# Two transformer layers with masked attention, squared-ReLU feed-forward and layer norms

A Trainium2 kernel in Tile, and a series of changes to it. Each change is traced through the code, then its result is given.

The kernel runs two transformer layers over 256 tokens of width 1024; the residual stream lives in two `[P, D]` buffers, `xtok[0]` and `xtok[1]`. The code first builds a plan: each `op` names an engine, a closure and the `(buffer, key)` pairs that it reads and writes, and takes the last writers of those pairs, and for a write also their readers since, as its `preds`. Matrix products run on TensorE, most of them from high and low `F32R` parts, and accumulate in PSUM banks tagged "tp" and "acc"; VectorE and ScalarE do softmax, normalisation and the squared ReLU, and GpSimd takes the power for the inverse deviation. A `Buf` whose tag is in `PLACES` sits at a fixed place in an arena, and its views `t`, `raw`, `bits` and `half` are separate tensors that `alloc_sbuf_tensor_at` puts on the same bytes. The token buffers are filled by `load_x`, updated by `combine` and `ln_half`, and finished by `ln_half` and `ln_last`, which store the output.

## The inputs

The reference program's inputs, by name, type and shape:

~~~text
x: float32 [1, 256, 1024]
moba_w_qkv: float32 [1, 1024, 3072]
moba_w_o: float32 [1, 1024, 1024]
dil_w_qkv: float32 [1, 1024, 2304]
dil_w_o: float32 [1, 768, 1024]
mlp_w_in: float32 [2, 1024, 4096]
mlp_w_out: float32 [2, 4096, 1024]
ln_mix_g: float32 [2, 1024]
ln_mix_b: float32 [2, 1024]
ln_mlp_g: float32 [2, 1024]
ln_mlp_b: float32 [2, 1024]
~~~

## The kernel

This version passes the check below. Parts that the changes do not touch are left out, as marked.

~~~python
from contextlib import ExitStack
import concourse.bass as bass
import concourse.tile as tile
from concourse import mybir
from concourse._compat import with_exitstack
F32 = mybir.dt.float32
F32R = mybir.dt.float32r
BF16 = mybir.dt.bfloat16
AF = mybir.ActivationFunctionType
ALU = mybir.AluOpType
P = 128
S = 256
D = 1024
KT = D // P
DFF = 4096
NH0 = 16
NH1 = 12
HD = 64
NG = 3
DEPTH = 2
ALPHA = (2.0 * DEPTH) ** 0.25
EPS = 1e-5
SCALE = HD ** -0.5
NEG = -1.0e30
HUGE = 3.0e38
NCH = DFF // 512
NX = (1, 1)
TAIL = (6, 4, 6, 6)
ADD_ENG = "DVE"
ORDER0 = "qk-0 qk-1 x-0 v-0 s-0 x-1 qk-2 o-0 s-1 g-0 qk-3 o-1 s-2 b-0 s-3 v-1 t-2 p-3"
HEAD1 = '00'
STEPS = (
# ... lines 33 to 35 left out
DUO_CUT = 3
FIRST_WIDE = False
X0_ACT = False
SCALE_ACT = (False, True)
Y_DMA = ("", "")
MIX = "fdfd"
SQUARES = ("A" * 16,) * 2
def kinds_of(i):
    at = {int(x[-1], 16): {"m": "S", "n": "D"}.get(x[0], x[0]) for x in STEPS[i].split() if x[0] in "oOsSDmn"}
    return [at[p] for p in range(DFF // 256)]
ORDER1 = "qk-0 qk-1 s-0 s-1 gb-0 v-01 qk-2 p-0 v-10 v-11 s-2 p-3"
HEADS1 = (0, 4, 8, 1, 5, 9, 2, 6, 10, 3, 7, 11)
OTAGS = {"o": "acc", "p": "tp", "t": "tp"}
HOMES = (("ta", "ta"), ("pt0", "pt1"))
NTA = 6
NW = 36
NFIRST = 6
HELD, HELD_ON = 3, 2
BEHIND = {(0, 2): 64, (1, 0): 384, (1, 2): 1}
STAGE_PARTS = (
# ... lines 56 to 60 left out
WARM = (512,) * 6 + (384,)
AHEAD = {'turn': (1.0, 4.0), 'head': (0.5, 0.5), 'score': (3.0, 2.5, 3.0, 3.0, 3.0, 3.0, 3.0), 'prob': (-1.0, 5.0, -1.0, -1.0, -1.0, -1.0), 'weigh': 0.0, 'square': -1.0}
BEGIN = {"SP": 0.74, "DVE": 0.86, "ACT": 0.76, "POOL": 1.2, "PE": 0.78}
LAT = 0.14
LATS = {("DVE", "DVE"): 0.12, ("DVE", "POOL"): 0.2}
PE_OUT, PE_IN = 0.25, 0.4
PE_COLD = 5.3
ISSUE, FETCH = 0.47, 1.27
BURST = 18.0
RATES = ((2.4, 380e3), (3.0, 270e3), (4.6, 235e3), (5.5, 120e3), (BURST, 390e3), (1e9, 400e3))
LANDED = (0.55, 4.0)
POOL_FETCH = 3.5
def latency(p, q):
    if p.eng == "SP" or p.xfer and p.eng == "POOL":
        return LANDED[p.end > BURST]
    if p.eng == "PE":
        return 0.0 if q.eng == "PE" else PE_OUT
    return PE_IN if q.eng == "PE" else LATS.get((p.eng, q.eng), LAT)
def landed(o, t, bus):
    t = max(t + (POOL_FETCH if o.eng == "POOL" else FETCH), bus)
    nbytes = o.xfer
    return t + nbytes / next(rate for until, rate in RATES if t < until)
class Buf:
    def __init__(self, pool, shape, dtype, tag, name):
# ... lines 85 to 94 left out
        self.halves = {}
    def half(self, i, dtype):
        if (i, dtype) not in self.halves:
            self.halves[i, dtype] = self.pool.at([P, 512], dtype, self.tag, self.place, f"{self.name}_{i}_{dtype.name}", 2048 * i)
        return self.halves[i, dtype]
    @property
    def raw(self):
        if self.plain is None:
            self.plain = self.pool.at(self.shape, F32, self.tag, self.place, self.name + "_raw")
        return self.plain
    @property
    def bits(self):
        if "bits" not in self.halves:
            self.halves["bits"] = self.pool.at(self.shape, F32R, self.tag, self.place, self.name + "_bits")
        return self.halves["bits"]
    @property
    def t(self):
        if self.real is None and self.tag in PLACES:
            self.real = self.pool.at(self.shape, self.dtype, self.tag, self.place, self.name)
        if self.real is None:
            self.real = self.pool.tile(self.shape, self.dtype, tag=self.tag, name=self.name)
        return self.real
class Op:
    __slots__ = ("n", "eng", "cost", "fn", "preds", "succs", "bufs", "due", "wait", "ready", "end", "xfer", "early", "ahead")
class Plan:
    def __init__(self):
# ... lines 121 to 125 left out
    def buf(self, pool, shape, dtype, tag, cap, name):
# ... lines 127 to 133 left out
        return b
    def op(self, eng, cost, fn, reads=(), writes=(), xfer=0.0, early=0.0, ahead=0.0):
        o = Op()
        o.n, o.eng, o.cost, o.fn, o.xfer = len(self.ops), eng, cost, fn, xfer
        o.early, o.ahead = early, ahead
        o.preds, o.succs, o.bufs = set(), [], set()
        for group, is_write in ((reads, False), (writes, True)):
            for item in group:
                b, key = item if isinstance(item, tuple) else (item, None)
                o.bufs.add(b)
                for k, st in b.state.items():
                    if key is None or k is None or k == key:
                        if st[0] is not None:
                            o.preds.add(st[0])
                        if is_write:
                            o.preds.update(st[1])
                st = b.state.setdefault(key, [None, []])
                if is_write:
                    if key is None:
                        b.state = {None: [o, []]}
                    else:
                        st[0], st[1] = o, []
                else:
                    st[1].append(o)
        o.preds.discard(o)
        for p in o.preds:
            p.succs.append(o)
        for b in o.bufs:
            b.left += 1
            b.ops.append(o)
        self.ops.append(o)
        return o
# ... lines 166 to 283 left out
ARENA = ("w",)
PLACES = {
# ... lines 286 to 288 left out
AREA = 168576
SHIFTS = {
# ... lines 291 to 318 left out
LOOSE = ("tp", "w", "ta")
WINDOW = 1
BANKS = ("tp", "acc")
REUSE = ("tp", "ta")
GB_AT = "ndb"
MASK_AT = "ndb"
CELLS = [("q0hi", 1), ("q0lo", 1), ("q1hi", 1), ("q1lo", 1)] + [("pt0", 2), ("pt1", 2)] * 2
BIG = [("ahi", 3), ("alo", 3)] * 2
LAYOUT = (
    "xs0 xs1 ahi alo ropet q0hi q0lo q1hi q1lo pt0 pt1 ident"
).split()
LAST_SPANS = (
# ... lines 331 to 333 left out
PATIENT = {'DVE': 0.1, 'ACT': 0.1}
IDLE = 0.6
# ... lines 336 to 358 left out
):
# ... lines 360 to 363 left out
    nc.alloc_sbuf_tensor("arena", [P, AREA // 4], F32)
    base = nc.sbuf_base - AREA
    sb = ctx.enter_context(tc.tile_pool(name="sb", bufs=1))
    ps_pool = ctx.enter_context(tc.tile_pool(name="ps", bufs=1, space=bass.MemoryType.PSUM))
    class Bufs:
        def __init__(self, pl, bufs):
            self.pl, self.bufs = pl, bufs
        def tile(self, shape, dtype, tag, name):
            return self.pl.tile(shape, dtype, tag=tag, name=name, bufs=self.bufs)
        def at(self, shape, dtype, tag, place, name, past=0):
            first, size = PLACES[tag]
            return nc.alloc_sbuf_tensor_at(name, shape, dtype, offset=base + first + size * place + past).ap()
    def mk(shape, dt, tag, bufs, space=None):
        uid[0] += 1
        return plan.buf(Bufs(space or sb, bufs), shape, dt, tag, bufs, f"{tag}_{uid[0]}")
    def psum(tag):
        return mk([P, 512], F32, tag, 4, ps_pool)
    def f32(ap):
        return ap.bitcast(F32)
    def act(n, aps=0, sbuf=False):
        return n / 1200 + (0.093 if sbuf else 0.055) + 0.093 * aps
    def dve(n, aps=0, fast=False):
        return n / (1920 if fast else 960) + 0.07 + 0.06 * aps
    def dma(dst, src, reads=(), writes=(), nbytes=0, eng="SP"):
        queue = nc.sync if eng == "SP" else nc.scalar
        op(eng, ISSUE, lambda: queue.dma_start(dst(), src), reads, writes, xfer=nbytes)
# ... lines 390 to 398 left out
    def mm(out_ap, lhsT, rhs, start, stop):
        nc.tensor.matmul(out_ap, lhsT, rhs, start=start, stop=stop)
    class W:
        pass
    def w_tile():
        t = mk([P, 1024], F32R, "w", NW)
        return t
    def home():
        t = mk([P, 1024], F32, "w", NW)
        return t
    class Half:
        def __init__(self, b, i, names=(None,)):
            self.b, self.i, self.names = b, i, names
            self.keys = [(b, (i, n)) for n in names]
        @property
        def t(self):
            return self.b.t[:, self.i * 512 : self.i * 512 + 512]
        @property
        def bits(self):
            return self.b.bits[:, self.i * 512 : self.i * 512 + 512]
    def load_w(src, n=1024):
# ... lines 420 to 462 left out
        def part(self, j):
            return next(i for i, (c0, c1) in enumerate(self.parts) if c0 <= S + j * P < c1)
# ... lines 465 to 472 left out
            def go():
                x = xs[kt // 4].t[:, kt % 4, :, :]
                x = x.rearrange("p h s -> p (h s)") if len(parts) == 2 else x[:, parts[0], :]
                mm(ps.t[:, side], w.t[:, c], x, start, stop)
# ... lines 477 to 510 left out
    def load_x(m):
        t = mk([P, D], F32, "tok", 2)
        dma(lambda: t.t, x[m * P : (m + 1) * P, :], (), [t], P * D * 4)
        xtok.append(t)
    def load_row(i, src):
        t = home()
        def go():
            for c in (slice(0, 512), slice(512, D)):
                nc.sync.dma_start(t.t[:, c], src[i].partition_broadcast(P)[:, c])
# ... lines 520 to 524 left out
    def load_gb(i):
        return load_row(i, lng), load_row(i, lnb)
    def xk(kt, ms):
        return [(xs[kt // 4], (part, kt, m)) for part in range(2) for m in ms]
    def mm_wstat_wide(tiles):
        def go_hi(ps, w, kt):
            both = xs[kt // 4].t[:, kt % 4, :, :].rearrange("p h s -> p (h s)")
            mm(ps.t, w.hi.t[:, kt * P : (kt + 1) * P], both, kt == 0, False)
        def go_lo(ps, w, kt):
            mm(ps.t[:, S:], w.lo.t[:, kt * P : (kt + 1) * P], xs[kt // 4].t[:, kt % 4, 0, :], False, kt == KT - 1)
# ... lines 535 to 562 left out
    def part(t, c0, n):
        return lambda: t.t[:, c0 : c0 + n]
    class Cells:
        def __init__(self):
            self.small = list(CELLS)
            self.big = list(BIG)
            self.half = []
# ... lines 570 to 594 left out
    def split_to(src, hi, lo, n):
        (t, c0, keys), (h, hc, hk), (l, lc, lk) = src, hi, lo
        split(n, part(t, c0, n), part(h, hc, n), part(l, lc, n), [(t, k) for k in keys], [(h, hk)], [(l, lk)], sbuf=True)
    def spare():
        return mk([P, 512], F32R, "ta", NTA), 0, 0
# ... lines 600 to 638 left out
    def duo_rest(pair, x, dma_sums, y_dma):
# ... lines 640 to 645 left out
        def wide(t, h, l):
            both = [(t, 0), (t, 1)]
            out = both if l is t else [(l, 0), (l, 1)]
            split(1024, lambda: t.raw, lambda: h.t, lambda: l.t, both, [(h, 0), (h, 1)], out, sbuf=True)
            return [(part(h, c, 512), part(l, c, 512), [(h, c // 512), (l, c // 512)]) for c in (0, 512)]
# ... lines 651 to 661 left out
        return w2, w3, w4, w5, w6, w7
    def begins(bank):
        fresh, bank.begun = not bank.begun, True
        return fresh
    def mm_duo(bank, a, w, last):
        ah, al, ak = a
        wh, wl, wk = w
        fresh = begins(bank)
        def go():
            for i, (x, y) in enumerate(((ah, wh), (ah, wl), (al, wh))):
                mm(bank.t, x(), y(), fresh and i == 0, last and i == 2)
        op("PE", 3 * (512 / 2400 + 0.0135), go, ak + wk, [bank])
    def rows_of(ahi, alo, j):
        def get(m):
            t = slice(m * P, (m + 1) * P)
            return (lambda: ahi.t[:, j, t]), (lambda: alo.t[:, j, t]), [(ahi, (j, m)), (alo, (j, m))]
        return get
    def mm_rows(pieces, item, m, behind=()):
        get, w, last = item
        ah, al, ak = get(m)
        fresh = [begins(p[0]) for p in pieces]
        def go():
            a, b = ah(), al()
            for (acc, c0, n), begin in zip(pieces, fresh):
                mm(acc.t[:, :n], a, w.hi.t[:, c0 : c0 + n], begin, False)
                mm(acc.t[:, :n], a, w.lo.t[:, c0 : c0 + n], False, False)
            for acc, c0, n in pieces:
                mm(acc.t[:, :n], b, w.hi.t[:, c0 : c0 + n], False, last)
        op(
            "PE", 3 * sum(p[2] / 2400 + 0.0135 for p in pieces), go,
            [(w.hi, 0), (w.lo, 0), *ak, *behind], [p[0] for p in pieces],
        )
    def tt(n, out_ap, a, b, alu, r, w, eng="DVE", extra=0.0):
        if eng == "DVE":
            op("DVE", dve(n) + extra, lambda: nc.vector.tensor_tensor(out_ap(), a(), b(), op=alu), r, w)
        else:
            op("POOL", n / 480 + 0.17, lambda: nc.gpsimd.tensor_tensor(out_ap(), a(), b(), op=alu), r, w)
    def stt(n, aps, dst, a, s, b, o0, o1, r, w):
        op(
            "DVE", dve(n, aps),
            lambda: nc.vector.scalar_tensor_tensor(dst(), a(), s(), b(), op0=o0, op1=o1), r, w,
        )
    def rotate(xy, ropet):
        def pair(ap):
            return ap.rearrange("p (i s) -> p i s", i=2)
        def table(i):
            return ropet.t[:, i, :].unsqueeze(1).to_broadcast([P, 2, S])
        prods = []
        for half, ps in enumerate(xy):
# ... lines 711 to 721 left out
            for dst, i in ((a, half), (b, 1 - half)) if src is b else ((b, 1 - half), (a, half)):
                tt(512, lambda dst=dst: pair(dst.t), lambda src=src: pair(src.t), lambda i=i: table(i), ALU.mult,
                   [src, ropet], [dst])
            prods.append((a, b))
        (xc, xs_), (ys, yc) = [(p[0], p[1]) for p in prods]
        out = []
        for i, (a, b, alu) in enumerate(((xc, ys, ALU.subtract), (yc, xs_, ALU.add))):
            tt(512, lambda a=a: a.t, lambda a=a: a.t, lambda b=b: b.t, alu, [a, b], [a])
            hi, lo = mk([P, 512], F32R, f"q{i}hi", 1), mk([P, 512], F32R, f"q{i}lo", 1)
            split(512, lambda a=a: a.t, lambda hi=hi: hi.t, lambda lo=lo: lo.t, [a], [hi], [lo], sbuf=True)
            out.append((hi, lo))
        return out
    def proj_wide(ws):
        tiles = [(psum("acc"), w) for w in ws]
        mm_wstat_wide(tiles)
        return [ps for ps, _ in tiles]
# ... lines 738 to 745 left out
    def score(qk, spans, more=None):
        banks = [psum("tp") for _ in range(4)]
        def go():
            off = 0
            for m, keys in spans:
                n = keys.stop - keys.start
                for t in range(3):
                    for i, part in enumerate(qk):
                        for h, ps in enumerate(banks):
                            r = slice(32 * h, 32 * h + 32)
                            mm(
                                ps.t[:, off : off + n], part[t == 2].t[r, m * P : (m + 1) * P],
# ... lines 758 to 770 left out
        def __init__(self, cost, go, reads, writes, after):
            self.cost, self.go, self.reads, self.writes, self.after = cost, go, reads, writes, after
        def with_(self, other):
            def go():
                self.go()
                other.go()
            def after():
                self.after()
                other.after()
            return Visit(self.cost + other.cost, go, self.reads + other.reads, self.writes + other.writes, after)
        def alone(self):
            op("PE", self.cost + 0.3, self.go, self.reads, self.writes, ahead=AHEAD["weigh"])
            self.after()
    def mask_min(n, dst, src, mask, init, accum, r, w):
        op(
            "DVE", n / 960 + 0.076,
            lambda: nc.vector.tensor_tensor_reduce(
                out=dst(), in0=src(), in1=mask(), scale=-SCALE, scalar=init(), op0=ALU.add, op1=ALU.min,
                accum_out=accum(),
            ),
            r, w,
        )
    def exps(n, e, bias, total, r, w):
        op(
            "ACT", act(n, 2, True),
            lambda: nc.scalar.activation(e(), e(), AF.Exp, bias=bias(), scale=-1.0, accum_out=total()), r, w,
        )
    def recip(sm):
        op("DVE", 0.08, lambda: nc.vector.reciprocal(sm.t, sm.t), [sm], [sm])
    def scale_by(n, e, s, r, w, layer):
        if SCALE_ACT[layer]:
            op("ACT", act(n, 1, True), lambda: nc.scalar.activation(e(), e(), AF.Copy, scale=s()), r, w)
        else:
            op("DVE", dve(n, 1, True), lambda: nc.vector.tensor_scalar(e(), e(), s(), None, op0=ALU.mult), r, w)
    def transposes(ps, pairs, r, ahead=None):
        ident = late["ident"]
        def go():
            for c, src in pairs:
                nc.tensor.transpose(ps.t[:, c : c + P].bitcast(F32R), src(), ident.t)
        op("PE", 0.068 * len(pairs), go, list(r) + [ident], [ps], ahead=AHEAD["prob"][turns["prob"]] if ahead is None else ahead)
    halves = (slice(0, P), slice(P, S))
    def copy_out(n, ps, tag):
        t = mk([P, 512], F32, tag, NTA if tag == "ta" else 2)
        op("ACT", act(n), lambda: nc.scalar.activation(t.t[:, :n], ps.t[:, :n], AF.Copy), [ps], [t])
        return t
    def weigh(o, v, vc, pt, n, c0, start, stop):
        for h in range(2):
            c = slice(vc + 64 * h, vc + 64 * h + 64)
            mm(o.t[64 * h : 64 * h + 64, c0 : c0 + n], v.t[:, c], pt(h), start, stop)
    def attn_out(o, c0, ahi, alo, j, src, key=None):
        keys = [(j, 0), (j, 1)]
        c = slice(c0, c0 + S)
        view = (lambda ap: ap.rearrange("p (a b c) -> p a b c", a=4, b=4)) if src else (lambda ap: ap)
        split(
            S, (lambda: o.t[:, c].rearrange("p (c b a) -> p a b c", a=4, b=4)) if src else (lambda: o.t[:, c]),
            lambda: view(ahi.t[:, j, :]), lambda: view(alo.t[:, j, :]), [(o, key)],
            [(ahi, k) for k in keys], [(alo, k) for k in keys],
        )
    def pv_causal(pairs, v, cols, ahi, alo, js, tag, homes=("pt0", "pt1")):
        pt0 = []
        for p0, p1, r0, r1 in pairs:
            t0 = psum("tp")
            transposes(
                t0,
                [(h * S, p0[h]) for h in range(2)] + [(h * S + P, lambda h=h, p1=p1: p1[h]()[:, 0:P]) for h in range(2)],
                r0 + r1,
            )
            pt0.append(copy_out(512, t0, homes[0]))
        t1 = psum("tp")
        transposes(
            t1, [((2 * i + h) * P, lambda h=h, p1=x[1]: p1[h]()[:, P:S]) for i, x in enumerate(pairs) for h in range(2)],
            [r for x in pairs for r in x[3]],
        )
        pt1 = copy_out(512, t1, homes[1])
        o = psum(tag)
        def go():
            for i, c in enumerate(cols):
                weigh(o, v[0], c, lambda h: pt0[i].t[:, h * S : (h + 1) * S], S, i * S, True, False)
                weigh(o, v[1], c, lambda h: pt1.t[:, (2 * i + h) * P : (2 * i + h + 1) * P], P, i * S + P, False, True)
        def after():
            for i, j in enumerate(js):
                attn_out(o, i * S, ahi, alo, j, True)
        turns["prob"] += 1
        return Visit(1.28, go, [*v[0].keys, *v[1].keys, *pt0, pt1], [o], after)
    def pv_unit(e, vs, ahi, alo, tag, homes=("pt0", "pt1")):
        r = [k for row in e for t in row for k in t.keys]
        pts = []
        for kb in range(2):
            t = psum("tp")
            transposes(
                t, [(h * S + m * P, lambda h=h, m=m, kb=kb: e[m][h].bits[:, kb * P : (kb + 1) * P])
                    for h in range(2) for m in range(2)], r,
            )
            pts.append(copy_out(512, t, homes[kb]))
        for gi in (1, 2):
            t = psum("tp")
            c0 = P + gi * P
            transposes(
                t, [(h * S + m * P, lambda h=h, m=m, c0=c0: e[m][h].bits[:, c0 : c0 + P])
                    for h in range(2) for m in range(2)], r,
            )
# ... lines 872 to 883 left out
                    )
        def go():
            for gi in range(NG):
                part(gi)
        def after():
            for gi in range(NG):
                attn_out(o[gi // 2], gi % 2 * S, ahi, alo, gi, False)
        turns["prob"] += 1
        return Visit(1.72, go, [k for v, _ in vs for t in v for k in t.keys] + pts, o, after)
    def evac_v(ps, n, b, m):
        v = Half(b, m)
        op("ACT", act(n), lambda: nc.scalar.activation(v.t[:, :n], ps.t[:, :n], AF.Copy), [ps], v.keys)
        return v
    def act_tiles():
        return mk([P, 4, S], F32R, "ahi", 3), mk([P, 4, S], F32R, "alo", 3)
    def ln_stats(st, ns, guarded=False):
        mv = mk([P, 2], F32, "mv", 3)
        rs = mk([P, 2], F32, "rstd", 3)
        op("DVE", 0.24, lambda: nc.vector.bn_aggr(mv.t, st.t[:, :ns, :]), [st], [mv])
        if guarded:
            op("POOL", 0.98, lambda: nc.gpsimd.tensor_tensor(rs.t[:, 1:2], mv.t[:, 1:2], expo.t, op=ALU.pow),
               [mv, expo], [(rs, 1)])
            return mv, rs
        op("DVE", 0.07, lambda: nc.vector.tensor_scalar(rs.t[:, 0:1], mv.t[:, 1:2], EPS, None, op0=ALU.add),
           [mv], [(rs, 0)])
        op("POOL", 0.98, lambda: nc.gpsimd.tensor_tensor(rs.t[:, 1:2], rs.t[:, 0:1], expo.t, op=ALU.pow),
           [(rs, 0), expo], [(rs, 1)])
        return mv, rs
    def guard(st, i):
        op("DVE", 0.07, lambda: nc.vector.tensor_scalar(st.t[:, i, 2:3], st.t[:, i, 2:3], D * EPS, None, op0=ALU.add),
           [(st, i)], [(st, i)])
    def store(z, m, c, key, early, eng="SP"):
        queue = nc.sync if eng == "SP" else nc.scalar
        op(eng, ISSUE, lambda: queue.dma_start(out[m * P : (m + 1) * P, c], z.t[:, c]), [(z, key)], (), early=early)
    def ln_last(left, right, extra, gb, alpha):
        g, b = gb
        z = xtok[1]
        st = mk([P, 4, 6], F32, "bst", 2)
        for bank, c0, n, k in ((right, 512, S, 1), (left, 0, 512, 0)):
            c = slice(c0, c0 + n)
            stt(n, 0, lambda c=c: z.t[:, c], lambda c=c: z.t[:, c], lambda: alpha, lambda bank=bank, n=n: bank.t[:, :n],
                ALU.mult, ALU.add, [(z, k), bank], [(z, k)])
            for i in range(c0 // S, (c0 + n) // S):
                op("DVE", dve(S), lambda i=i: nc.vector.bn_stats(st.t[:, i, :], z.t[:, i * S : (i + 1) * S]),
                   [(z, k)], [(st, i)])
        guard(st, 2)
        op("DVE", dve(S), lambda: nc.vector.bn_stats(st.t[:, 3, :], extra.t[:, :S]), [extra], [(st, 3)])
        mv, rs = ln_stats(st, 4, True)
        for n, keys in ((768, (0, 1)), (S, (2,))):
            c = slice(768, D) if n == S else slice(0, 768)
            src = (lambda: extra.t[:, :S]) if n == S else (lambda c=c: z.t[:, c])
            stt(n, 1, lambda c=c: z.t[:, c], src, lambda: mv.t[:, 0:1], lambda c=c: g.t[:, c], ALU.subtract, ALU.mult,
                [extra if n == S else (z, k) for k in keys] + [mv, g], [(z, k) for k in keys])
        for eng, c0, n, keys, queue in LAST_SPANS:
            c = slice(c0, c0 + n)
            r, w = [(z, k) for k in keys] + [(rs, 1)], [(z, ("out", c0))]
            if eng == "POOL":
                op("ACT", act(n, 1, True), lambda c=c: nc.scalar.activation(z.t[:, c], z.t[:, c], AF.Copy, scale=rs.t[:, 1:2]), r, w)
                op("POOL", 0.1 + n / 320, lambda c=c: nc.gpsimd.tensor_tensor(z.t[:, c], z.t[:, c], b.t[:, c], op=ALU.add), w + [b], w)
            else:
                stt(n, 1, lambda c=c: z.t[:, c], lambda c=c: z.t[:, c], lambda: rs.t[:, 1:2], lambda c=c: b.t[:, c],
                    ALU.mult, ALU.add, r + [b], w)
            store(z, 1, c, ("out", c0), -c0 / 512, queue)
    def ln_half(banks, m, gb, last, ahead, alpha):
        g, b = gb
        z = xtok[m]
        st = mk([P, 4, 6], F32, "bst", 2)
        prev = []
        for n, bank in enumerate(banks):
            c = slice(n * 512, (n + 1) * 512)
            stt(512, 0, lambda c=c: z.t[:, c], lambda c=c: z.t[:, c], lambda: alpha, lambda bank=bank: bank.t,
                ALU.mult, ALU.add, [(z, n), bank] + prev, [(z, n)])
            op("DVE", dve(512), lambda n=n, c=c: nc.vector.bn_stats(st.t[:, n, :], z.t[:, c]), [(z, n)], [(st, n)])
            prev = [(st, n)]
        mv, rs = ln_stats(st, 2)
        for n in range(2):
            c = slice(n * 512, (n + 1) * 512)
            stt(512, 1, lambda c=c: z.t[:, c], lambda c=c: z.t[:, c], lambda: mv.t[:, 0:1], lambda c=c: g.t[:, c],
                ALU.subtract, ALU.mult, [(z, n), mv, g], [(z, n)])
            stt(512, 1, lambda c=c: z.t[:, c], lambda c=c: z.t[:, c], lambda: rs.t[:, 1:2], lambda c=c: b.t[:, c],
                ALU.mult, ALU.add, [(z, n), (rs, 1), b], [(z, n)])
            if last:
                store(z, m, c, n, 8.0 - n)
            else:
                ps = psum("tp")
                transposes(
                    ps, [(j * P, lambda k=n * 4 + j: z.bits[:, k * P : (k + 1) * P]) for j in range(4)], [(z, n)],
                    ahead,
                )
                t = slice(m * P, (m + 1) * P)
                keys = [(n * 4 + j, m) for j in range(4)]
                split(
                    512, lambda ps=ps: ps.t.rearrange("p (j s) -> p j s", j=4), lambda n=n: xs[n].t[:, :, 0, t],
                    lambda n=n: xs[n].t[:, :, 1, t], [ps], [(xs[n], (0, *k)) for k in keys],
                    [(xs[n], (1, *k)) for k in keys],
                )
    def new_acc():
        return [[(psum("acc"), n * 512, 512) for n in range(2)] for _ in range(2)]
    def out_and_ln(acc, items, ntail, gb, last, between, alpha=ALPHA):
        k = len(items) - ntail
        for item in items[:k]:
            for m in range(2):
                mm_rows(acc[m], item, m)
        for m in range(2):
            if last and m == 1:
                left, right = acc[m][0][0], acc[m][1][0]
                extra, c0 = psum("tp"), 512 + S
                z = xtok[1]
                ones = nc.const_aps.tensor
                begun = right.begun
                def claim():
                    op(
                        "PE", 0.11,
                        lambda: mm(extra.t[:, :S], ones(1.0, [P, P], BF16), ones(1.0, [P, S], BF16), True, False), [right], [extra],
                    )
                if begun:
                    claim()
                for n, item in enumerate(items[k:]):
                    mm_rows([(right, 512, S)], item, m)
                    if not n and not begun:
                        claim()
                if begun:
                    stt(S, 0, lambda: extra.t[:, :S], lambda: z.t[:, c0:], lambda: alpha, lambda: right.t[:, S:],
                        ALU.mult, ALU.add, [(z, 1), right], [extra])
                else:
                    op("ACT", act(S, 0, True), lambda: nc.scalar.activation(extra.t[:, :S], z.t[:, c0:], AF.Copy, scale=alpha),
                       [(z, 1)], [extra])
                for item in items[k:]:
                    mm_rows(acc[m][:1], item, m, [right])
                extra.begun = True
                for item in items[k:]:
                    mm_rows([(extra, c0, S)], item, m, [left])
                ln_last(left, right, extra, gb, alpha)
                continue
            for piece in acc[m]:
                for item in items[k:]:
                    mm_rows([piece], item, m)
            if m == 1 and between:
                between()
            ln_half([p[0] for p in acc[m]], m, gb, last, AHEAD["turn"][m], alpha)
    def relu_sq(ps, u, i, eng):
        t, c0, _ = u
        h = part(t, c0 + i * S, S)
        op("ACT", act(S), lambda: nc.scalar.activation(h(), ps.t[:, S:], AF.Copy), [ps], [(t, i)])
        tt(S, h, lambda: ps.t[:, :S], h, ALU.add, [ps, (t, i)], [(t, i)])
        if not i:
            return
        both = [(t, 0), (t, 1)]
        c = part(t, c0, 512)
        if eng == "A":
            op("ACT", act(512, 0, True), lambda: nc.scalar.activation(c(), c(), AF.Relu), both, both)
            op("ACT", act(512, 0, True), lambda: nc.scalar.activation(c(), c(), AF.Square), both, both)
        else:
            stt(512, 0, c, c, lambda: 0.0, c, ALU.max, ALU.mult, both, both)
    def relu_sq_tok(ps, m, ahi, alo):
        r = mk([P, 512], F32, "ta", NTA)
        op("ACT", act(512), lambda: nc.scalar.activation(r.t, ps.t, AF.Relu), [ps], [r])
        op("ACT", act(512, 0, True), lambda: nc.scalar.activation(r.t, r.t, AF.Square), [r], [r])
        pt = psum("tp")
        transposes(pt, [(j * P, lambda j=j: r.bits[:, j * P : (j + 1) * P]) for j in range(4)], [r], AHEAD["square"])
        t = slice(m * P, (m + 1) * P)
        keys = [(j, m) for j in range(4)]
        split(
# ... lines 1047 to 1049 left out
    class Mlp:
        def __init__(self, i, last):
            self.i, self.last = i, last
            self.nx = NX[i]
        def head(self):
            i, nx = self.i, self.nx
            self.ws = [[load_w(win[i][c * 4 + j]) for j in range(4)] for c in range(nx)]
            self.chunks = {c: act_tiles() for c in range(nx)}
            self.half(0)
        def half(self, m):
            ps = [psum("tp") for _ in range(self.nx)]
            for c in range(self.nx):
                mm_xstat(ps[c], self.ws[c], m, 512, "x", AHEAD["head"][m])
            for c in range(self.nx):
                relu_sq_tok(ps[c], m, *self.chunks[c])
        def rest(self, between):
            i, nx, chunks = self.i, self.nx, self.chunks
            self.half(1)
            acc = [[None, None], [None, None]]
            def bank(m, n):
                if acc[m][n] is None:
                    acc[m][n] = (psum("acc"), n * 512, 512)
                return acc[m][n]
# ... lines 1073 to 1091 left out
            def do_first(pairs, tag):
                for _ in firsts(pairs, tag):
                    pass
            def firsts(pairs, tag):
                loads = [load_w(win[i][2 * p + k]) for p in pairs for k in (1, 0)]
                size = 1 if tag == "acc" else len(loads)
                for at in range(0, len(loads), size):
                    tiles = [(psum(tag), w) for w in loads[at : at + size]]
                    mm_wstat_wide(tiles)
                    for k, (ps, _) in enumerate(tiles, at):
                        p, half = pairs[k // 2], k % 2
                        n = {"O": 2, "S": 4, "D": 4}.get(kinds[p], 0)
                        if not half:
                            u = cells.take(F32) if not n else (mk([P, 512], F32, "ta", NTA), 0, 0)
                            homes = [cells.take(F32R, True) for _ in range(n)]
                            taken[p] = homes or [u]
                            held[p] = u, homes
                        relu_sq(ps, held[p][0], half, SQUARES[i][p])
                        if half and n:
                            ready(p)
                    yield
# ... lines 1113 to 1122 left out
            def do_out(p, late):
                for k, get in enumerate(do_pair(p)):
                    final = len(tail) == ntail - 1
                    item = (get, load_w(wout[i][p][:, k * 1024 : k * 1024 + 1024]), final)
                    if late:
                        tail.append(item)
                    else:
                        for m in range(2):
                            mm_rows([bank(m, n) for n in range(2)], item, m)
            heads = {}
            def ahead(p):
# ... lines 1134 to 1138 left out
            def do_duo(p):
                for _ in duos(p):
                    pass
            def duos(p):
                left[0] -= 1
                if not prods:
                    prods.extend(psum("tp") for _ in range(4))
                ahead(p)
                x, w1 = heads[p]
                a11, a12, a22, s1, s2, s3, s4 = do_pair(p)
                w2, w3, w4, w5, w6, w7 = duo_rest(wout[i][p], x, kinds[p] == "D", "%x" % p in Y_DMA[i])
                final = not left[0]
                for k, (b, a, w) in enumerate((
                    (bank(0, 0)[0], a12, w2), (bank(0, 1)[0], s4, w3), (prods[0], a11, w1), (prods[1], s1, w5),
                    (prods[3], s3, w7), (prods[2], s2, w6), (bank(1, 0)[0], a22, w4),
                )):
                    if k == DUO_CUT:
                        yield
                    mm_duo(b, a, w, final and b in prods)
                yield
            def do_mixed(p, q):
                a, b = firsts((p,), "acc"), duos(q)
                for x in MIX:
                    next(a if x == "f" else b)
                for _ in a:
                    pass
                for _ in b:
                    pass
            def combine():
                p1, p5, p6, p7 = prods
                z0, z1 = xtok
                t = mk([P, 512], F32, "ta", NTA)
                w = lambda x: (lambda: x.t)
                lo, hi = slice(0, 512), slice(512, 1024)
                op("ACT", act(512), lambda: nc.scalar.activation(t.t, p1.t, AF.Copy), [p1], [t])
                stt(512, 0, lambda: z0.t[:, lo], lambda: z0.t[:, lo], lambda: ALPHA, w(p1), ALU.mult, ALU.add, [(z0, 0), p1], [(z0, 0)])
                tt(512, w(t), w(p6), w(t), ALU.subtract, [p6, t], [t])
                stt(512, 0, lambda: z0.t[:, hi], lambda: z0.t[:, hi], lambda: ALPHA, w(t), ALU.mult, ALU.add, [(z0, 1), t], [(z0, 1)])
                tt(512, lambda: z0.t[:, hi], lambda: z0.t[:, hi], w(p5), ALU.subtract, [(z0, 1), p5], [(z0, 1)])
                tt(512, w(t), w(p7), w(t), ALU.subtract, [p7, t], [t])
                for n, (c, alu) in enumerate(((lo, ALU.add), (hi, ALU.subtract))):
                    stt(512, 0, lambda c=c: z1.t[:, c], lambda c=c: z1.t[:, c], lambda: ALPHA, w(t), ALU.mult, alu, [(z1, n), t], [(z1, n)])
                tt(512, lambda: z1.t[:, hi], lambda: z1.t[:, hi], w(p5), ALU.subtract, [(z1, 1), p5], [(z1, 1)])
            late_ = False
            for step in steps:
                c = int(step[1], 16) if len(step) > 1 else 0
                if step == GB_AT:
                    gb = load_gb(2 * i + 1)
                if step == MASK_AT and i == 0:
                    ropes.append(const(rope1, [P, 2, S], "ropet"))
                    late["m1"] = m1 = home()
                    dma(lambda: m1.t.rearrange("p (m c) -> p m c", m=2), mask1, (), [m1], P * 1024 * 4)
                if step[0] == "f":
                    do_first((2 * c, 2 * c + 1), "tp")
                elif step[0] == "g":
                    do_first((c,), "acc")
                elif step[0] == "p":
                    ahead(c)
                elif step[0] in "mn":
                    do_mixed(c, int(step[2], 16))
                elif step[0] in "oO":
                    do_out(c, late_)
                elif step[0] in "sSD":
                    do_duo(c)
                else:
                    combine()
                    late_ = True
            for m in range(2):
                for n in range(2):
                    bank(m, n)
            out_and_ln(acc, tail, len(tail), gb, self.last, between, 1.0)
    def layer0(between):
        attn = [act_tiles() for _ in range(2)]
        V = [None, None]
        def do_v(n):
            ws = [load_w(wv0[n * 4 + j]) for j in range(4)]
            if n == 0:
# ... lines 1216 to 1218 left out
                dma(lambda: raw.t[:, :P], ident_in, (), [raw], P * P * 4)
                op("ACT", act(P, 0, True), lambda: nc.scalar.activation(late["ident"].t, raw.t[:, :P], AF.Copy), [raw], [late["ident"]])
            V[n], b = [], home()
            for m in range(2):
# ... lines 1223 to 1225 left out
        def softmax(qk, more):
            banks = score(qk, [(1, slice(0, S)), (0, slice(0, P))], more)
            m0 = late["m0"]
            def mask(c):
                return m0.t[:, c]
            pairs = []
            for a in range(2):
# ... lines 1233 to 1236 left out
                for h in range(2):
                    bank = banks[2 * a + h]
                    regs.append((e, slice(S + h * S, S + (h + 1) * S), bank, slice(0, S), slice(0, S), 2 * h + 1, S))
                    regs.append((e, slice(h * P, (h + 1) * P), bank, slice(S, S + P), slice(P, S), 2 * h, P))
                for e, c, s, sc, mc, i, n in regs:
                    mask_min(
# ... lines 1243 to 1251 left out
            for e, sm, regs in pairs:
                recip(sm)
                for e, c, s, sc, mc, i, n in regs:
                    scale_by(n, lambda e=e, c=c: e.t[:, c], lambda sm=sm, i=i: sm.t[:, i : i + 1], [sm, (e, i)], [(e, i)], 0)
                p0 = [lambda h=h, e=e: e.bits[:, h * P : (h + 1) * P] for h in range(2)]
                p1 = [lambda h=h, e=e: e.bits[:, S + h * S : S + (h + 1) * S] for h in range(2)]
                out.append((p0, p1, [(e, 0), (e, 2)], [(e, 1), (e, 3)]))
            return out
        def project(g):
            def half(i):
                j = 4 * g + 2 * i
                if j < NFIRST:
                    return lambda: first_ps[j : j + 2] if FIRST_WIDE else first_ps[j // 2]
                return lambda: proj_wide([load_w(wqk0[j + t - NFIRST]) for t in range(2)])
            return rotate([half(0), half(1)], ropes[0])
        qk, sm, visits, held = {}, {}, [], []
        for step, p in (x.split("-") for x in ORDER0.split()):
# ... lines 1269 to 1304 left out
    def layer1_head():
        for step in HEAD1.split():
            v1(int(step[0]), int(step[1]))
    def layer1(between):
# ... lines 1309 to 1311 left out
        for step, a in (x.split("-") for x in ORDER1.split()):
# ... lines 1313 to 1323 left out
            elif step == "s":
                if gi == 0:
# ... lines 1326 to 1332 left out
                    ]
                banks = score(qk.pop(gi), [(m, slice(0, S)) for m in range(2)], visits.pop(0) if visits else None)
                done = []
                for bank, head in zip(banks, HEADS1[4 * gi : 4 * gi + 4]):
                    g, u, h = head // 4, head % 4 // 2, head % 2
                    e, st, sm = units[u]
                    n, c0 = (S, 0) if g == 0 else (P, P + g * P)
                    for m in range(2):
                        i = 2 * h + m
                        off = m * S + (m * P if g else 0)
                        mask_min(
                            n, lambda t=e[m][h], c0=c0, n=n: t.t[:, c0 : c0 + n],
                            lambda bank=bank, off=off, n=n: bank.t[:, off : off + n],
                            lambda m=m, c0=c0, n=n: m1.t[:, m * 512 + c0 : m * 512 + c0 + n],
                            lambda st=st, g=g, i=i: HUGE if g == 0 else st.t[:, g - 1, i : i + 1],
                            lambda st=st, g=g, i=i: st.t[:, g, i : i + 1],
                            [bank, m1] + ([(st, (g - 1, i))] if g else []), [e[m][h].keys[g], (st, (g, i))],
                        )
                    if g == NG - 1:
# ... lines 1352 to 1360 left out
                for u, h in done:
                    e, st, sm = units[u]
                    c = slice(2 * h, 2 * h + 2)
                    k = [(sm, 2 * h + m) for m in range(2)]
                    op("DVE", 0.08, lambda sm=sm, c=c: nc.vector.reciprocal(sm.t[:, c], sm.t[:, c]), k, k)
                    for m in range(2):
                        t, i = e[m][h], 2 * h + m
# ... lines 1368 to 1390 left out
def _token_order():
    import numpy as np
    return np.arange(S).reshape(16, 4, 4).transpose(2, 1, 0).reshape(S)
# ... lines 1394 to 1400 left out
    def quads(q, k, heads):
        n = len(heads) // 4
        t = [x.reshape(D, -1, HD)[:, heads].reshape(D, n, 4, 2, 32).transpose(0, 1, 3, 2, 4) for x in (q, k)]
        t = np.stack(t, axis=3)
        return t.reshape(D, 2 * n * 4 * HD)
    def col_tiles(w):
        n = w.shape[1] // P
        return w.reshape(KT, P, n, P).transpose(2, 1, 0, 3).reshape(n, P, KT * P)
    def wide_tiles(w, n):
        c = w.shape[1] // n
        return w.reshape(4, 2, P, c, n).transpose(3, 0, 2, 1, 4).reshape(c * 4, P, 2 * n)
# ... lines 1412 to 1462 left out
_INS = ["x", "xw0", "wqk0", "wv0", "wo0", "wqk1", "wv1a", "wv1b", "wo1", "win", "wout", "lng", "lnb", "rope0", "rope1", "mask0",
        "mask1", "ident"]
def kernel(**inputs):
# ... lines 1466 to 1473 left out
    for name in _INS:
        v = _np.ascontiguousarray(data[name])
        arrays[f"in_{name}_dram"] = v
        args.append(
            nc.dram_tensor(f"in_{name}_dram", v.shape, _mybir.dt.from_np(v.dtype), kind="ExternalInput").ap()
        )
    o = nc.dram_tensor("out_0_dram", (S, D), _mybir.dt.float32, kind="ExternalOutput").ap()
# ... lines 1481 to 1487 left out
~~~

## The check

Each version is built for the chip and then run in the instruction-level simulator with its race detector on. The run must end, and the outputs must be finite and agree with the reference within bounds. A version can fail by a data race (a PSUM bank conflict among them), a semaphore race, a deadlock, NaN or inf, wrong values, a read of memory that it has not written, or a refusal by the build. The simulator fills memory that was never written with NaN and refuses most reads of bytes that still belong to an earlier tile. Tile gives a tile its slot at its first write; tiles of one tag take their slots in the order in which the code first writes them, while other ready work may be reordered; a deadlock over slots is found when the kernel is built.

## Change 1, to the kernel above

~~~diff
--- before.py
+++ after.py
@@ -914,14 +914,14 @@
            [(st, i)], [(st, i)])
     def store(z, m, c, key, early, eng="SP"):
         queue = nc.sync if eng == "SP" else nc.scalar
-        op(eng, ISSUE, lambda: queue.dma_start(out[m * P : (m + 1) * P, c], z.t[:, c]), [(z, key)], (), early=early)
+        op(eng, ISSUE, lambda: queue.dma_start(out[m * P : (m + 1) * P, c], z()), [key], (), early=early)
     def ln_last(left, right, extra, gb, alpha):
         g, b = gb
         z = xtok[1]
         st = mk([P, 4, 6], F32, "bst", 2)
         for bank, c0, n, k in ((right, 512, S, 1), (left, 0, 512, 0)):
             c = slice(c0, c0 + n)
-            stt(n, 0, lambda c=c: z.t[:, c], lambda c=c: z.t[:, c], lambda: alpha, lambda bank=bank, n=n: bank.t[:, :n],
+            stt(n, 0, lambda c=c: z.t[:, c], lambda c0=c0, n=n: z.half(c0 // 512, F32)[:, :n], lambda: alpha, lambda bank=bank, n=n: bank.t[:, :n],
                 ALU.mult, ALU.add, [(z, k), bank], [(z, k)])
             for i in range(c0 // S, (c0 + n) // S):
                 op("DVE", dve(S), lambda i=i: nc.vector.bn_stats(st.t[:, i, :], z.t[:, i * S : (i + 1) * S]),
@@ -943,7 +943,8 @@
             else:
                 stt(n, 1, lambda c=c: z.t[:, c], lambda c=c: z.t[:, c], lambda: rs.t[:, 1:2], lambda c=c: b.t[:, c],
                     ALU.mult, ALU.add, r + [b], w)
-            store(z, 1, c, ("out", c0), -c0 / 512, queue)
+            store(lambda c=c: z.t[:, c], 1, c, (z, ("out", c0)), -c0 / 512, queue)
+    halved = set()
     def ln_half(banks, m, gb, last, ahead, alpha):
         g, b = gb
         z = xtok[m]
@@ -951,19 +952,22 @@
         prev = []
         for n, bank in enumerate(banks):
             c = slice(n * 512, (n + 1) * 512)
-            stt(512, 0, lambda c=c: z.t[:, c], lambda c=c: z.t[:, c], lambda: alpha, lambda bank=bank: bank.t,
+            zn = lambda n=n: z.half(n, F32)
+            stt(512, 0, zn, zn if (m, n) in halved else lambda c=c: z.t[:, c], lambda: alpha, lambda bank=bank: bank.t,
                 ALU.mult, ALU.add, [(z, n), bank] + prev, [(z, n)])
-            op("DVE", dve(512), lambda n=n, c=c: nc.vector.bn_stats(st.t[:, n, :], z.t[:, c]), [(z, n)], [(st, n)])
+            op("DVE", dve(512), lambda n=n: nc.vector.bn_stats(st.t[:, n, :], z.half(n, F32)), [(z, n)], [(st, n)])
             prev = [(st, n)]
+            halved.add((m, n))
         mv, rs = ln_stats(st, 2)
         for n in range(2):
             c = slice(n * 512, (n + 1) * 512)
-            stt(512, 1, lambda c=c: z.t[:, c], lambda c=c: z.t[:, c], lambda: mv.t[:, 0:1], lambda c=c: g.t[:, c],
+            zn = lambda n=n: z.half(n, F32)
+            stt(512, 1, zn, zn, lambda: mv.t[:, 0:1], lambda c=c: g.t[:, c],
                 ALU.subtract, ALU.mult, [(z, n), mv, g], [(z, n)])
-            stt(512, 1, lambda c=c: z.t[:, c], lambda c=c: z.t[:, c], lambda: rs.t[:, 1:2], lambda c=c: b.t[:, c],
+            stt(512, 1, zn, zn, lambda: rs.t[:, 1:2], lambda c=c: b.t[:, c],
                 ALU.mult, ALU.add, [(z, n), (rs, 1), b], [(z, n)])
             if last:
-                store(z, m, c, n, 8.0 - n)
+                store(zn, m, c, (z, n), 8.0 - n)
             else:
                 ps = psum("tp")
                 transposes(
@@ -1003,10 +1007,10 @@
                     if not n and not begun:
                         claim()
                 if begun:
-                    stt(S, 0, lambda: extra.t[:, :S], lambda: z.t[:, c0:], lambda: alpha, lambda: right.t[:, S:],
+                    stt(S, 0, lambda: extra.t[:, :S], lambda: z.half(1, F32)[:, S:], lambda: alpha, lambda: right.t[:, S:],
                         ALU.mult, ALU.add, [(z, 1), right], [extra])
                 else:
-                    op("ACT", act(S, 0, True), lambda: nc.scalar.activation(extra.t[:, :S], z.t[:, c0:], AF.Copy, scale=alpha),
+                    op("ACT", act(S, 0, True), lambda: nc.scalar.activation(extra.t[:, :S], z.half(1, F32)[:, S:], AF.Copy, scale=alpha),
                        [(z, 1)], [extra])
                 for item in items[k:]:
                     mm_rows(acc[m][:1], item, m, [right])
@@ -1169,16 +1173,15 @@
                 z0, z1 = xtok
                 t = mk([P, 512], F32, "ta", NTA)
                 w = lambda x: (lambda: x.t)
-                lo, hi = slice(0, 512), slice(512, 1024)
                 op("ACT", act(512), lambda: nc.scalar.activation(t.t, p1.t, AF.Copy), [p1], [t])
-                stt(512, 0, lambda: z0.t[:, lo], lambda: z0.t[:, lo], lambda: ALPHA, w(p1), ALU.mult, ALU.add, [(z0, 0), p1], [(z0, 0)])
+                stt(512, 0, lambda: z0.half(0, F32), lambda: z0.half(0, F32), lambda: ALPHA, w(p1), ALU.mult, ALU.add, [(z0, 0), p1], [(z0, 0)])
                 tt(512, w(t), w(p6), w(t), ALU.subtract, [p6, t], [t])
-                stt(512, 0, lambda: z0.t[:, hi], lambda: z0.t[:, hi], lambda: ALPHA, w(t), ALU.mult, ALU.add, [(z0, 1), t], [(z0, 1)])
-                tt(512, lambda: z0.t[:, hi], lambda: z0.t[:, hi], w(p5), ALU.subtract, [(z0, 1), p5], [(z0, 1)])
+                stt(512, 0, lambda: z0.half(1, F32), lambda: z0.half(1, F32), lambda: ALPHA, w(t), ALU.mult, ALU.add, [(z0, 1), t], [(z0, 1)])
+                tt(512, lambda: z0.half(1, F32), lambda: z0.half(1, F32), w(p5), ALU.subtract, [(z0, 1), p5], [(z0, 1)])
                 tt(512, w(t), w(p7), w(t), ALU.subtract, [p7, t], [t])
-                for n, (c, alu) in enumerate(((lo, ALU.add), (hi, ALU.subtract))):
-                    stt(512, 0, lambda c=c: z1.t[:, c], lambda c=c: z1.t[:, c], lambda: ALPHA, w(t), ALU.mult, alu, [(z1, n), t], [(z1, n)])
-                tt(512, lambda: z1.t[:, hi], lambda: z1.t[:, hi], w(p5), ALU.subtract, [(z1, 1), p5], [(z1, 1)])
+                for n, alu in enumerate((ALU.add, ALU.subtract)):
+                    stt(512, 0, lambda n=n: z1.half(n, F32), lambda n=n: z1.half(n, F32), lambda: ALPHA, w(t), ALU.mult, alu, [(z1, n), t], [(z1, n)])
+                tt(512, lambda: z1.half(1, F32), lambda: z1.half(1, F32), w(p5), ALU.subtract, [(z1, 1), p5], [(z1, 1)])
             late_ = False
             for step in steps:
                 c = int(step[1], 16) if len(step) > 1 else 0
~~~

The change moves most reads and writes of the token buffers in `ln_half`, `combine`, `out_and_ln`, `ln_last` and `store` from `z.t` to `z.half(n, F32)`, with the set `halved` choosing the first read. Two things are to be checked: whether the transposes reading `z.bits` are ordered after the writes through `z.half`, and whether `halved` selects `z.t` exactly where `load_x` wrote the value last.

The second `stt` pair of `ln_half` writes `zn` under `[(z, n)]`, and `transposes` lists `[(z, n)]` as its reads. `op` keeps state per `Buf` and key, not per view, so that `stt` enters the `preds` of the transposes. With k = n * 4 + j they read columns 512n to 512n + 511, the bytes of half n. The kernel above already transposes `F32R` `z.bits` over bytes written through the separate tensor `z.t`, so such a read is accepted.

`load_x` writes `t.t`, and `halved` starts empty. The test is evaluated while the ops are built, with `halved.add((m, n))` after it: the first call per pair reads `z.t`, each later one `z.half`. Between calls only `combine` writes, through `z.half`; it belongs to the feed-forward, so the `ln_half` calls that end the attention before it have already written both halves that it reads.

The fill of `extra` reads half 1. In `ln_last`, `z.half(1, F32)[:, :256]` and `z.half(0, F32)[:, :512]` are columns 512 to 767 and 0 to 511. Both come out through `z.t`, and 768 to 1023 are written there from `extra`. Every later `z.t` read therefore follows a `z.t` write.

Verdict: it passes the check.

Result: the version passed the check.

## Change 2, to the kernel above

~~~diff
--- before.py
+++ after.py
@@ -921,7 +921,7 @@
         st = mk([P, 4, 6], F32, "bst", 2)
         for bank, c0, n, k in ((right, 512, S, 1), (left, 0, 512, 0)):
             c = slice(c0, c0 + n)
-            stt(n, 0, lambda c=c: z.t[:, c], lambda c=c: z.t[:, c], lambda: alpha, lambda bank=bank, n=n: bank.t[:, :n],
+            stt(n, 0, lambda c=c: z.t[:, c], lambda c0=c0, n=n: z.half(c0 // 512, F32)[:, :n], lambda: alpha, lambda bank=bank, n=n: bank.t[:, :n],
                 ALU.mult, ALU.add, [(z, k), bank], [(z, k)])
             for i in range(c0 // S, (c0 + n) // S):
                 op("DVE", dve(S), lambda i=i: nc.vector.bn_stats(st.t[:, i, :], z.t[:, i * S : (i + 1) * S]),
~~~

In the first `stt` of `ln_last`, the token input is read through `z.half(c0 // 512, F32)[:, :n]` in place of `z.t[:, c]`, while the output stays on `z.t`. Two things are to be checked: whether that read is ordered after the last write of those bytes through `z.t`, and whether the half view names the same columns as `c` in both loop passes.

Every printed write of `xtok[1]` before `ln_last`, in `load_x`, `ln_half` and `combine`, goes through `t.t`, `z.t` or `z1.t`. The `stt` lists `(z, k)` as a read, so `op` adds the last writer of that key to its `preds`. The order holds.

`half(i, dtype)` starts 2048 * i bytes into the place, which is 512 * i F32 columns. In the first pass c0 = 512 and n = 256 give `z.half(1, F32)[:, :256]`, columns 512 to 767; in the second, `z.half(0, F32)[:, :512]` is columns 0 to 511. Both equal `c`.

What decides is who owns the bytes. `half` calls `self.pool.at`, which allocates a further tensor over the bytes of `z.t`, and no printed line writes through it. When the first pass reads half 1 on VectorE, columns 512 to 767 still belong to the tensor of `z.t`, and the simulator refuses the read. The Trainium skill's page "SBUF — State Buffer" encodes an operand as one start address with steps and counts, so a chip would fetch the right values; only the simulator's rule is broken.

Verdict: it reads memory that it has not written, or goes out of bounds.

Result: the version read memory that it had not written, or went out of bounds.

~~~text
RuntimeError: Attempt to read data for sbuf tensor tok_85_1_float32_5965 (id: 1008) accessed memory that's potentially conflicting with
  - tok_85_214 (line 375, id: 45)
~~~

## Change 3, on top of change 1

~~~diff
--- before.py
+++ after.py
@@ -971,7 +971,7 @@
             else:
                 ps = psum("tp")
                 transposes(
-                    ps, [(j * P, lambda k=n * 4 + j: z.bits[:, k * P : (k + 1) * P]) for j in range(4)], [(z, n)],
+                    ps, [(j * P, lambda n=n, j=j: z.half(n, F32R)[:, j * P : (j + 1) * P]) for j in range(4)], [(z, n)],
                     ahead,
                 )
                 t = slice(m * P, (m + 1) * P)
~~~

The transposes in `ln_half` now read their input from `z.half(n, F32R)`, sliced by `j`, in place of `z.bits`, sliced by `k`. Two things are to be checked: whether each transpose is ordered after the `stt` that writes the same bytes through `z.half(n, F32)`, and whether later writes through `z.half(n, F32)` wait for the transposes to finish reading.

The second `stt` pair in `ln_half` has `[(z, n)]` as its write list, and `transposes` passes `[(z, n)]` as its reads. `half(n, F32R)` and `half(n, F32)` are two entries of `self.halves`, but both belong to the one `Buf`, whose state `op` searches. The `stt` is therefore in the `preds` of the transposes. Both views start 2048 * n bytes into the place, and `j * P` inside half n is column 512n + 128j, the same as `k * P` with k = n * 4 + j. Reading bytes as `F32R` through a tensor other than the one that wrote them is what the transposes of the kernel above do with `z.bits` over `z.t`, and it is accepted there.

As a reader, the transposes op is appended to `st[1]` of `(z, n)`. The next writers of that key, the `stt` lines of `combine` or the first `stt` of the next `ln_half`, list `(z, n)`, `(z0, n)` or `(z1, n)` as a write, and `o.preds.update(st[1])` makes them wait. The elementwise instructions keep their `F32` views, so every one of them still reads through the tensor that wrote last.

Verdict: it passes the check.

Result: the version passed the check.

## Change 4, to the kernel above

~~~diff
--- before.py
+++ after.py
@@ -1003,10 +1003,10 @@
                     if not n and not begun:
                         claim()
                 if begun:
-                    stt(S, 0, lambda: extra.t[:, :S], lambda: z.t[:, c0:], lambda: alpha, lambda: right.t[:, S:],
+                    stt(S, 0, lambda: extra.t[:, :S], lambda: z.half(1, F32)[:, S:], lambda: alpha, lambda: right.t[:, S:],
                         ALU.mult, ALU.add, [(z, 1), right], [extra])
                 else:
-                    op("ACT", act(S, 0, True), lambda: nc.scalar.activation(extra.t[:, :S], z.t[:, c0:], AF.Copy, scale=alpha),
+                    op("ACT", act(S, 0, True), lambda: nc.scalar.activation(extra.t[:, :S], z.half(1, F32)[:, S:], AF.Copy, scale=alpha),
                        [(z, 1)], [extra])
                 for item in items[k:]:
                     mm_rows(acc[m][:1], item, m, [right])
~~~

The two alternative instructions that fill `extra` in `out_and_ln` now read the last 256 token columns through `z.half(1, F32)[:, S:]` in place of `z.t[:, c0:]`. Two things are to be checked: whether that read is ordered after the last write of those bytes through `z.t`, and whether the write to those columns through `z.t` in `ln_last` waits for that read.

The fill of `extra` lists `(z, 1)` as a read in both branches. The printed writers of `xtok[1]`, `load_x`, `ln_half` and `combine`, all list the buffer or that key as a write, so the last of them is in the fill's `preds`. `z.half(1, F32)[:, S:]` starts at 512 + 256 = 768, which equals `c0`.

In `ln_last` those columns are written by the `stt` with keys `(2,)`, so key 1 does not order it. It reads `extra`, though; the last writer of `extra` is `mm_rows`, which has the fill among its predecessors. The write waits for the read through that chain.

Ownership is what breaks. All those writers use `t.t`, `z.t` or `z1.t`, while `half` has `at` allocate a second tensor over columns 512 to 1023 that no printed instruction writes. Whichever branch is taken, VectorE or ScalarE reads columns 768 to 1023 through that tensor while the bytes still belong to `z.t`, and the simulator refuses it. A chip would read the correct bytes; only the simulator's rule is broken.

Verdict: it reads memory that it has not written, or goes out of bounds.

Result: the version read memory that it had not written, or went out of bounds.

~~~text
RuntimeError: Attempt to read data for sbuf tensor tok_85_1_float32_5924 (id: 1006) accessed memory that's potentially conflicting with
  - tok_85_214 (line 375, id: 45)
~~~

## Change 5, to the kernel above

~~~diff
--- before.py
+++ after.py
@@ -951,9 +951,10 @@
         prev = []
         for n, bank in enumerate(banks):
             c = slice(n * 512, (n + 1) * 512)
-            stt(512, 0, lambda c=c: z.t[:, c], lambda c=c: z.t[:, c], lambda: alpha, lambda bank=bank: bank.t,
+            zn = lambda n=n: z.half(n, F32)
+            stt(512, 0, zn, zn, lambda: alpha, lambda bank=bank: bank.t,
                 ALU.mult, ALU.add, [(z, n), bank] + prev, [(z, n)])
-            op("DVE", dve(512), lambda n=n, c=c: nc.vector.bn_stats(st.t[:, n, :], z.t[:, c]), [(z, n)], [(st, n)])
+            op("DVE", dve(512), lambda n=n: nc.vector.bn_stats(st.t[:, n, :], z.half(n, F32)), [(z, n)], [(st, n)])
             prev = [(st, n)]
         mv, rs = ln_stats(st, 2)
         for n in range(2):
~~~

In `ln_half`, the first `stt` now reads and writes `z.half(n, F32)` and `bn_stats` reads it, while the later `stt` pair, the transposes and `store` keep their views. Two things are to be checked: whether the first `stt` is ordered after earlier writes through `z.t`, including the load in `load_x`, and whether the later `z.t` reads are ordered after the write through `z.half`.

`load_x` writes the whole buffer through `t.t` with the write list `[t]`, key None. A read of `(z, n)` matches state key None in `op`, so the load is in the `preds` of the first `stt`. Order is not the trouble. `zn` calls `half`, and `at` gives it a separate tensor, 2048 * n bytes into the place of `z.t`. On the first call, with m = 0 and n = 0, columns 0 to 511 have been written by the DMA into the tensor of `z.t`, and nothing has been written through half 0. The `stt` takes that half as its input, and the simulator refuses the read, since the bytes still belong to `z.t`.

The later `stt` pair is ordered by `(z, n)` as well, yet its first instruction reads `z.t[:, c]` after the first `stt` would have handed those bytes to `z.half`. That is the same fault in the other direction. It needs `mv`, which follows `bn_stats` of both halves, so the first fault is met before it. A chip would see the same bytes either way.

Verdict: it reads memory that it has not written, or goes out of bounds.

Result: the version read memory that it had not written, or went out of bounds.

~~~text
RuntimeError: Attempt to read data for sbuf tensor tok_60_0_float32_1438 (id: 229) accessed memory that's potentially conflicting with
  - tok_60_162 (line 375, id: 35)
~~~

## Change 6, on top of change 3

~~~diff
--- before.py
+++ after.py
@@ -921,7 +921,7 @@
         st = mk([P, 4, 6], F32, "bst", 2)
         for bank, c0, n, k in ((right, 512, S, 1), (left, 0, 512, 0)):
             c = slice(c0, c0 + n)
-            stt(n, 0, lambda c=c: z.t[:, c], lambda c0=c0, n=n: z.half(c0 // 512, F32)[:, :n], lambda: alpha, lambda bank=bank, n=n: bank.t[:, :n],
+            stt(n, 0, lambda c=c: z.t[:, c], lambda c=c: z.t[:, c], lambda: alpha, lambda bank=bank, n=n: bank.t[:, :n],
                 ALU.mult, ALU.add, [(z, k), bank], [(z, k)])
             for i in range(c0 // S, (c0 + n) // S):
                 op("DVE", dve(S), lambda i=i: nc.vector.bn_stats(st.t[:, i, :], z.t[:, i * S : (i + 1) * S]),
~~~

The first `stt` of `ln_last` goes back to reading its token input through `z.t[:, c]`, while `combine`, `ln_half` and the fill of `extra` keep using `z.half`. Two things are to be checked: whether that `z.t` read is ordered after the last write of those bytes through `z.half`, and whether the writes through `z.t` in `ln_last` wait for the read that fills `extra`.

In the version it starts from, the printed writers of `xtok[1]` between `load_x` and `ln_last` are `ln_half` and `combine`, and both write through `z.half` or `z1.half`. Each lists `(z, n)` or `(z1, n)` as a write, and the restored `stt` lists `(z, k)` as a read, so the last of them is in its `preds`.

The fill of `extra` lists `(z, 1)` as a read. The first pass writes `(z, 1)` and so takes that reader into its `preds`. The later write of columns 768 to 1023 reads `extra`, whose last writer, `mm_rows`, follows the fill. Both places hold as order.

The view is what fails. The first pass has c0 = 512 and n = 256, so it reads columns 512 to 767 through `z.t`. The last write of those bytes went through `half(1, F32)`, which `at` allocates as a tensor of its own, and no `z.t` write lies between. The bytes belong to the half, and the simulator refuses the VectorE read. On a chip both views name the same bytes, so only the simulator's rule is broken.

Verdict: it reads memory that it has not written, or goes out of bounds.

Result: the version read memory that it had not written, or went out of bounds.

~~~text
RuntimeError: Attempt to read data for sbuf tensor tok_85_214 (id: 45) accessed memory that's potentially conflicting with
  - tok_85_1_float32_1542 (line 375, id: 248)
~~~
